# A change to a kernel

A Trainium2 kernel in Tile for eight cores. Each change is traced through the code before it is run; then its result is given, and at the end why.

## The inputs

From the reference program:

~~~python
D_MODEL = 1024
BATCH = 1
SEQ = 256
DEPTH = 2
N_MIXERS = 2
CHUNK = 128
PLE_DIM = 256
LN_EPS = 1e-5
ALPHA = (2 * DEPTH) ** 0.25
BETA = (8 * DEPTH) ** -0.25
GM_HALF = 3 * D_MODEL
GM_GROUPS = 8
GM_GROUP_DIM = GM_HALF // GM_GROUPS
ML_INNER = 2 * D_MODEL
ML_HEADS = 4
ML_HEAD_DIM = ML_INNER // ML_HEADS
ML_CONV = 4
ML_QKV_BLOCK = 4
ML_NBLOCKS = ML_INNER // ML_QKV_BLOCK
D_FF = -(-8 * D_MODEL // (3 * 256)) * 256
N_A = (DEPTH + 1) // 2
N_B = DEPTH // 2
kernel_name = "hybrid_gmlp_mlstm_deepnorm_trunk"
~~~

The reference program's inputs, by name, type and shape, before any split over the cores:

~~~text
x: bfloat16 [1, 256, 1024]
p: bfloat16 [2, 1, 256, 256]
gm_w_in: bfloat16 [1, 1024, 6144]
gm_ln_g: bfloat16 [1, 3072]
gm_ln_b: bfloat16 [1, 3072]
gm_w_s: bfloat16 [1, 8, 128, 128]
gm_b_s: bfloat16 [1, 8, 128]
gm_w_out: bfloat16 [1, 3072, 1024]
ml_w_in: bfloat16 [1, 1024, 4096]
ml_conv_w: bfloat16 [1, 4, 2048]
ml_conv_b: bfloat16 [1, 2048]
ml_w_q: bfloat16 [1, 512, 4, 4]
ml_w_k: bfloat16 [1, 512, 4, 4]
ml_w_v: bfloat16 [1, 512, 4, 4]
ml_w_gates: bfloat16 [1, 6144, 8]
ml_b_gates: bfloat16 [1, 8]
ml_skip: bfloat16 [1, 2048]
ml_norm_g: bfloat16 [1, 4, 512]
ml_w_out: bfloat16 [1, 2048, 1024]
ln1_g: bfloat16 [2, 1024]
ln1_b: bfloat16 [2, 1024]
ln2_g: bfloat16 [2, 1024]
ln2_b: bfloat16 [2, 1024]
ffn_w_gate: bfloat16 [2, 1024, 2816]
ffn_w_up: bfloat16 [2, 1024, 2816]
ffn_w_down: bfloat16 [2, 2816, 1024]
ple_w_proj: bfloat16 [2, 256, 1024]
ple_w_gate: bfloat16 [2, 1024, 1024]
ple_b_gate: bfloat16 [2, 1024]
~~~

## The kernel

This version passes the check below. Parts that the changes do not touch are left out, as marked.

~~~python
import concourse.bass as bass
from concourse import mybir
from concourse.masks import make_identity
G = [list(range(8))]
C8 = ("core_a", "core_b", "hbm")
C4 = ("core_a", "core_b")
AF = mybir.ActivationFunctionType
ALU = mybir.AluOpType
BF = mybir.dt.bfloat16
F32 = mybir.dt.float32
I32 = mybir.dt.int32
ET = mybir.EngineType
AX = mybir.AxisListType
ALPHA = float((2 * 2) ** 0.25)
EPS = 1e-5
# ... lines 16 to 38 left out
        self.eng, self.dur, self.fn, self.name = eng, dur, fn, name
        self.deps = [d for d in deps if d is not None]
        self.alloc, self.tbl, self.bias, self.idx = alloc, tbl, bias, idx
        self.users, self.handle, self.start, self.end = [], None, None, None
        self.slots = []
class Slot:
    def __init__(self, tag):
        self.tag, self.users, self.last = tag, [], {}
class Plan:
# ... lines 48 to 50 left out
    def op(self, eng, dur, fn, deps=(), name="", alloc=None, uses=(), tbl=None, bias=0.0):
        o = Op(eng, dur, fn, deps, name, alloc, tbl, bias, len(self.ops))
        o.slots = ([alloc] if alloc is not None else []) + list(uses)
        for u in o.slots:
            u.users.append(o)
        for d in o.deps:
            d.users.append(o)
        self.ops.append(o)
        return o
# ... lines 60 to 74 left out
        free = dict(t0)
# ... lines 76 to 164 left out
    def emit(self, load):
# ... lines 166 to 168 left out
        for o in sorted(self.ops, key=lambda o: (when(o), o.idx)):
            if o.eng in ("L", "LG"):
# ... lines 171 to 173 left out
                load(o.eng, o.fn, a.handle if a is not None else None)
# ... lines 175 to 178 left out
            past.append(o)
def kernel(tc, ins, outs):
    nc = tc.nc
    out = outs[0][0]
    PE, V, A, GP, SP = nc.tensor, nc.vector, nc.scalar, nc.gpsimd, nc.sync
    pid = SP.partition_id()
# ... lines 185 to 193 left out
    def act(n):
        return 0.06 + n * 0.00083
    with tc.sbuf_pool(name="cst", bufs=1) as cst, tc.sbuf_pool(name="wk", bufs=1) as wk, \
            tc.psum_pool(name="pp", bufs=1) as pbig:
        def big(name, shape=(128, 512), dt=F32):
            return pbig.tile(list(shape), dt, name=name, tag="big", bufs=5)
        def yps(name):
            return big(name)
        def lnps(name, c):
            return pbig.tile([128, 320], F32, name=name, tag=f"ln{c}", bufs=1)
        xin = [wk.tile([128, 1024], BF, name=f"xin{c}", tag=f"rv{c}", bufs=2) for c in range(2)]
        A.dma_start(out=xin[0][:], in_=ins["x"][0, 0:128, :])
        A.dma_start(out=xin[1][:], in_=ins["x"][0, 128:256, :])
# ... lines 207 to 209 left out
        A.preload_act_table(AF.Gelu_apprx_tanh)
        gw = ins["gm_w_in"][0].rearrange("(k p) n -> p k n", p=128)
        wv = cst.tile([128, 8, 384], BF, name="wv", tag="wv")
        wu = cst.tile([128, 8, 384], BF, name="wu")
        for hh in range(2):
            SP.dma_start(out=wv[:, 4 * hh:4 * hh + 4, :], in_=gw[:, 4 * hh:4 * hh + 4, bass.ds(pid * 384 + 3072, 384)])
        for hh in range(2):
            SP.dma_start(out=wu[:, 4 * hh:4 * hh + 4, :], in_=gw[:, 4 * hh:4 * hh + 4, bass.ds(pid * 384, 384)])
        idf = cst.tile([128, 128], F32, name="idf")
        make_identity(nc, idf[:])
        GP.dma_start(out=wsin[:], in_=ins["gm_w_s"][0, 0])
        GP.dma_start(out=vra[0:3, :], in_=ins["gm_ln_g"][0].rearrange("(k p) -> k p", p=128))
        GP.dma_start(out=vra[3:6, :], in_=ins["gm_ln_b"][0].rearrange("(k p) -> k p", p=128))
        GP.dma_start(out=bsrow[:], in_=ins["gm_b_s"][0])
        idb = cst.tile([128, 128], BF, name="idb")
        V.tensor_copy(idb[:], idf[:])
# ... lines 226 to 230 left out
        GP.memset(mhalf[:], -0.5)
        zer = cst.tile([128, 128], F32, name="zer")
        GP.memset(zer[:], 0.0)
        s16 = cst.tile([128, 16], BF, name="s16")
        s16f = cst.tile([128, 16], F32, name="s16f")
        V.reduce_sum(s16f[:], idf[:].rearrange("p (r t) -> p t r", t=16), axis=AX.X)
        V.tensor_copy(s16[:], s16f[:])
        tri = cst.tile([128, 128], BF, name="tri")
        GP.memset(tri[:], 1.0)
        GP.affine_select(out=tri[:], in_=tri[:], compare_op=ALU.is_ge, fill=0.0, base=0,
                         pattern=[[1, 128]], channel_multiplier=-1)
        warm = pbig.tile([128, 512], F32, name="warm", tag="warm", bufs=1)
        def spin(n):
            for _ in range(n):
                i = PE.matmul(warm[:], ones1[:], ones1[:].unsqueeze(1).to_broadcast([128, 4, 128]), start=True, stop=True)
# ... lines 246 to 248 left out
        for i, nm in enumerate(("ln1_g", "ln1_b", "ln2_g", "ln2_b", "ple_b_gate")):
            GP.dma_start(out=vrb[16 * i:16 * i + 16, :], in_=ins[nm].rearrange("l (k p) -> (l k) p", p=128))
        wgu = [cst.tile([128, 8, 2, 384], BF, name=f"wgu{l}") for l in range(2)]
        wdn = [cst.tile([128, 3, 1024], BF, name=f"wdn{l}") for l in range(2)]
        wpg = [cst.tile([128, 8, 1024], BF, name=f"wpg{l}", tag="wpg") for l in range(2)]
        wpp = [cst.tile([128, 2, 1024], BF, name=f"wpp{l}", tag="wpp") for l in range(2)]
        wxm = cst.tile([128, 8, 512], BF, name="wxm")
        wz = cst.tile([128, 8, 256], BF, name="wz")
        woutw = cst.tile([128, 3, 1024], BF, name="woutw", tag="wo")
        wmo = cst.tile([128, 3, 1024], BF, name="wmo", tag="wo")
        for l in range(2):
# ... lines 260 to 269 stand in the diff
        vrc = cst.tile([20, 128], BF, name="vrc")
        cbrow = cst.tile([128, 512], BF, name="cbrow")
        GP.memset(cbrow[:], 0.0)
        raw = cst.tile([128, 3, 4, 4], BF, name="raw")
        bgc = cst.tile([8, 1], BF, name="bgc")
        wgt = cst.tile([128, 3, 4, 8], BF, name="wgt")
        pown = [cst.tile([32, 256], BF, name=f"pown{l}") for l in range(2)]
        pidg = GP.partition_id()
        hpk = cst.tile([128, 256], BF, name="hpk")
        hbk, cgk, cbk = (cst.tile([128, 256], F32, name=n) for n in ("hbk", "cgk", "cbk"))
        gtk, btk, pbk = (cst.tile([128, 256], BF, name=n) for n in ("gtk", "btk", "pbk"))
        gbb = cst.tile([128, 8, 2, 32], BF, name="gbb")
        j32 = cst.tile([128, 32], F32, name="j32")
# ... lines 283 to 288 stand in the diff
        smallB, smallC, loads_gate, loads_p = [], [], [], [[], []]
        smallC.append(ld(vrc[0:2, :], ins["ml_skip"][0].rearrange("(k p) -> k p", p=128), 0.03, bias=15.0))
        smallC.append(ld(vrc[2:4, :], ins["ml_norm_g"][0, 0].rearrange("(k p) -> k p", p=128), 0.03, bias=15.0))
        smallC.append(ld(vrc[4:20, :], ins["ml_conv_w"][0].rearrange("j (t p) -> (j t) p", p=128), 0.03, bias=15.0))
        l_cb = ld(cbrow[0:1, :], ins["ml_conv_b"][:, :], 0.03, bias=15.0)
        l_raw = [ld(raw[:, i, :, :], ins[nm][0].rearrange("(t n) c d -> (n c) t d", t=4), 0.22, bias=15.0)
                 for i, nm in enumerate(("ml_w_q", "ml_w_k", "ml_w_v"))]
        l_bg = ld(bgc[:], ins["ml_b_gates"].rearrange("a g -> g a"), 0.03, bias=15.0)
        for i in range(3):
            loads_gate.append(ld(wgt[:, i, :, :], ins["ml_w_gates"][0, bass.ds((pidg // 2) * 512 + 2048 * i, 512), :].rearrange("(t p) g -> p t g", p=128), 0.22, bias=10.0))
        for l in range(2):
            for c in range(2):
                loads_p[l].append(ld(pown[l][c * 16:c * 16 + 16, :], ins["p"][l, 0, bass.ds(pidg * 16 + c * 128, 16), :], 0.03, bias=15.0))
        l_tok = [ld(t[32 * j:32 * j + 32, :], ins[nm][1:2, 256 * j:256 * j + 256].to_broadcast([32, 256]), 0.05, bias=3.0)
                 for t, nm in ((gtk, "ln2_g"), (btk, "ln2_b"), (pbk, "ple_b_gate")) for j in range(4)]
        go = ins["gm_w_out"][0].rearrange("(k p) n -> p k n", p=128)
        l_wout = [ld(woutw[:, k, :], go[:, k, :], 0.77) for k in range(3)]
        l_gu, l_dn, l_pp, l_pg = [[], []], [[], []], [[], []], [[], []]
        def ld_ffn(l):
            for nm, j in (("ffn_w_gate", 0), ("ffn_w_up", 1)):
                src = ins[nm][l].rearrange("(k p) n -> p k n", p=128)
                for hh in range(4):
                    l_gu[l].append(ld(wgu[l][:, 2 * hh:2 * hh + 2, j, 0:352], src[:, 2 * hh:2 * hh + 2, :], 0.55))
            for k in range(2):
                l_dn[l].append(ld(wdn[l][:, k, :], ins["ffn_w_down"][l, k * 128:k * 128 + 128, :], 0.77))
            l_dn[l].append(ld(wdn[l][0:96, 2, :], ins["ffn_w_down"][l, 256:352, :], 0.58))
        def ld_ple(l, deps_p=(), deps_g=()):
            src = ins["ple_w_proj"][l].rearrange("(k p) n -> p k n", p=128)
            for k in range(2):
                l_pp[l].append(ld(wpp[l][:, k, :], src[:, k, :], 0.77, deps_p))
            src = ins["ple_w_gate"][l].rearrange("(k p) n -> p k n", p=128)
            for k in range(8):
                l_pg[l].append(ld(wpg[l][:, k, :], src[:, k, :], 0.77, deps_g))
# ... lines 322 to 325 left out
        for hh in range(4):
            ks = slice(2 * hh, 2 * hh + 2)
            l_xm.append(ld(wxm[:, ks, :], mlw[:, ks, bass.ds((pid // 2) * 512, 512)], 0.77))
        for hh in range(2):
            ks = slice(4 * hh, 4 * hh + 4)
            l_z.append(ld(wz[:, ks, :], mlw[:, ks, bass.ds(pid * 256 + 2048, 256)], 0.77))
        ld_ffn(1)
        def load(eng, io, anchor):
            d = (SP if eng == "L" else GP).dma_start(out=io[0], in_=io[1])
# ... lines 335 to 338 left out
        def send(stream, dst, src, dur, deps, name, **kw):
            def fn():
                with tc.collective(replica_groups=G, shared_outs=[dst], sems=1, stream=stream) as cc:
                    (recv,) = cc.sems
                    inc = cc.remote_dma_broadcast_einops(dst, src, remote_sem=recv, **kw)
                    cc.wait_inc(recv, inc, acquire=[dst])
            return op("X", dur, fn, deps, name)
        def bc(col):
            return col.unsqueeze(2).to_broadcast([128, 8, 16])
        def bt(t):
            return t.unsqueeze(1).to_broadcast([128, 8, 16])
# ... lines 350 to 353 left out
        def rsqrt(dep, v, shape, nm, bias=0.0, pow_=False):
            y = wk.tile(shape, F32, name=f"rs_y{nm}")
            if pow_:
                return y, op("P", 0.5, lambda: GP.tensor_tensor(y[:], v, mhalf[:, 0:shape[1]], op=ALU.pow), dep if isinstance(dep, list) else [dep], bias=bias)
            a = wk.tile(shape, F32, name=f"rs_a{nm}")
            o = dep
            for dur, fn in (
                    (0.08, lambda: V.tensor_scalar(y[:].bitcast(I32), v.bitcast(I32), -0.5, RS_M, op0=ALU.mult, op1=ALU.add)),
                    (0.09, lambda: V.scalar_tensor_tensor(a[:], y[:], RS_0, y[:], op0=ALU.mult, op1=ALU.mult)),
                    (0.08, lambda: V.tensor_mul(a[:], a[:], v)),
                    (0.09, lambda: V.scalar_tensor_tensor(a[:], a[:], -RS_1, a[:], op0=ALU.add, op1=ALU.mult)),
                    (0.09, lambda: V.scalar_tensor_tensor(y[:], a[:], RS_2, y[:], op0=ALU.add, op1=ALU.mult))):
# ... lines 366 to 368 left out
        V.tensor_scalar(alid[:, 0, :], idf[:], ALPHA, None, op0=ALU.mult)
        V.scalar_tensor_tensor(alid[:, 1, :], idf[:], ALPHA, alid[:, 0, :], op0=ALU.mult, op1=ALU.subtract)
# ... lines 371 to 375 left out
        W_S, W_A, W_V, W_B, W_U, W_G = (arrives(t) for t in (6.6, 8.6, 5.7, 10.0, 8.2, 12.0))
        smallB.append(W_B)
# ... lines 378 to 380 left out
        ln1g = [vecB[:, l * 8:l * 8 + 8] for l in range(2)]
        ln1b = [vecB[:, 16 + l * 8:16 + l * 8 + 8] for l in range(2)]
# ... lines 383 to 385 left out
        def pe_t(name, n, src, dst, deps, idn=None):
            sl = Slot("big")
            h = {}
            def f():
                h["t"] = big(name, (128, 128), BF)
                return PE.transpose(h["t"][:, 0:n], src[0:n, :], idb[0:n, 0:n])
            a = op("PE", 0.08, f, deps, name, alloc=sl)
            return op("V", 0.2, lambda: V.tensor_copy(dst[:, 0:n], h["t"][:, 0:n]), [a], uses=[sl])
# ... lines 394 to 401 left out
        sl = Slot("big")
        a = op("PE", 0.08, f_wst, [W_S], alloc=sl)
        o_wsT = op("V", 0.2, lambda: V.tensor_mul(wsT[:], h0["wst"][:], tri[:]), [a], uses=[sl])
        def f_w1p():
            h0["w1p"] = big("w1p", (128, 2, 128))
            PE.matmul(h0["w1p"][:, 0, :], ones1[:], wsT[:], start=True, stop=True)
            return PE.matmul(h0["w1p"][:, 1, :], ones1[0:1, :], bsrow[:], start=True, stop=True)
        sl = Slot("big")
        a = op("PE", 0.2, f_w1p, [o_wsT, W_A], alloc=sl)
        b_ = op("V", 0.2, lambda: V.tensor_copy(bsrep[:], h0["w1p"][:, 1, :]), [a], uses=[sl])
        o_cadd = [op("V", 0.26, lambda m=m: V.scalar_tensor_tensor(cadd[:, m, :], h0["w1p"][:, 0, :], vecA[:, 3 + m:4 + m], bsrep[:], op0=ALU.mult, op1=ALU.add),
                     [b_, o_vecA], uses=[sl]) for m in range(3)]
        o_vecB = pe_t("vtb", 80, vrb, vecB, smallB)
# ... lines 415 to 441 stand in the diff
        crow2 = [cst.tile([128, 128], BF, name=f"crow2{l}") for l in range(2)]
        mxt = [cst.tile([128, 8, 16], BF, name=f"mx{c}") for c in range(2)]
        for t in crow2 + mxt:
            GP.memset(t[:], 0.0)
        cbias = [cst.tile([128, 8], F32, name=f"cbias{l}") for l in range(2)]
        gb2 = [cst.tile([128, 8, 2], BF, name=f"gb2{l}") for l in range(2)]
        cc8 = [cst.tile([128, 8], F32, name=f"cc8{l}") for l in range(2)]
        hb = [cst.tile([128, 8, 32], F32, name=f"hb{l}") for l in range(2)]
        def set_hp(l):
            h = {}
            s1, s2 = Slot("big"), Slot("big")
            pT = cst.tile([128, 2, 32], BF, name=f"pT{l}")
            def f1():
                h["pt"] = big(f"ppt{l}", (128, 2, 32), BF)
                for k in range(2):
                    i = PE.transpose(h["pt"][:, k, :], pown[l][:, k * 128:(k + 1) * 128], idb[0:32, 0:32])
                return i
            a = op("PE", 0.15, f1, loads_p[l], alloc=s1)
            a = op("V", 0.12, lambda: V.tensor_copy(pT[:], h["pt"][:]), [a], uses=[s1])
            def f2():
                h["pp"] = big(f"ppp{l}", (128, 8, 32))
                for m in range(8):
                    for k in range(2):
                        i = PE.matmul(h["pp"][:, m, :], wpp[l][:, k, m * 128:(m + 1) * 128], pT[:, k, :], start=(k == 0), stop=(k == 1))
                return i
            mm = op("PE", 0.4, f2, [a] + l_pp[l], alloc=s2)
            o = op("V", 0.33, lambda: V.tensor_scalar(hp[l][:], h["pp"][:], 0.5, None, op0=ALU.mult), [mm], uses=[s2])
            return mm, op("V", 0.33, lambda: V.tensor_add(hb[l][:], hp[l][:], ln2b[l].unsqueeze(2).to_broadcast([128, 8, 32])), [o, o_vecB])
        def set_crow2(l):
            h = {}
            s1, s2 = Slot("big"), Slot("big")
            a1 = op("V", 0.09, lambda: V.tensor_copy(gb2[l][:, :, 0], ln2g[l]), [o_vecB])
            a2 = op("V", 0.09, lambda: V.tensor_copy(gb2[l][:, :, 1], ln2b[l]), [o_vecB])
            a = None
            for q in range(4):
                def f1(q=q):
# ... lines 478 to 483 left out
                a = op("PE", 0.4, f1, [a1, a2] + l_pg[l] if q == 0 else [a], alloc=s1 if q == 0 else None, uses=[] if q == 0 else [s1])
            b = op("V", 0.09, lambda: V.tensor_scalar(cc8[l][:], h["c"][:, :, 0], -1.0, None, op0=ALU.mult), [a], uses=[s1])
            b2 = op("V", 0.09, lambda: V.tensor_add(cbias[l][:], h["c"][:, :, 1], pleb[l]), [a], uses=[s1])
            def f2():
                h["t"] = big(f"cct{l}", (8, 128))
                return PE.transpose(h["t"][:], cc8[l][:], idf[:])
            a = op("PE", 0.15, f2, [b], alloc=s2)
            return [b2, op("V", 0.2, lambda: V.tensor_copy(crow2[l][0:8, :], h["t"][:]), [a], uses=[s2])], b2
# ... lines 492 to 495 left out
        GP.memset(gw2[:], 0.0)
# ... lines 497 to 503 left out
        GP.memset(sel2[:], 0.0)
        gallt = [cst.tile([128, 128], F32, name=f"gall{c}") for c in range(2)]
        for c in range(2):
            GP.memset(gallt[c][:], 0.0)
        o_m32 = op("V", 0.2, lambda: V.reduce_sum(m32[:], idf[:].rearrange("p (n d) -> p n d", d=4), axis=AX.X))
        o_sg = op("V", 0.14, lambda: V.reduce_sum(selg[:], idf[0:64, 0:64].rearrange("p (r g) -> p g r", g=8), axis=AX.X))
        o_sel = [op("V", 0.14, lambda j=j: V.tensor_copy(sel2[0:64, j, :], selg[:, bass.ds(headv + 4 * j, 1)].to_broadcast([64, 128])), [o_sg, W_G]) for j in range(2)]
        o_bd = [[op("V", 0.2, lambda i=i, t=t: V.tensor_tensor(
            bd[:, i, t, :].rearrange("p (n d) -> p n d", d=4), raw[:, i, t, :].unsqueeze(1).to_broadcast([128, 32, 4]),
            m32[:].unsqueeze(2).to_broadcast([128, 32, 4]), op=ALU.mult), [l_raw[i], o_m32]) for t in range(4)] for i in range(3)]
        a = op("V", 0.09, lambda: V.reduce_sum(wbf[:], raw[:, 2, :, :], axis=AX.X), [l_raw[2]])
        o_wbar = op("V", 0.09, lambda: V.tensor_scalar(wbar[:], wbf[:], 1.0 / 512.0, None, op0=ALU.mult), [a])
        o_dg = [[op("A", 0.29, lambda j=j, t=t: A.activation(dg[:, j, t, :], idb[:], AF.Copy, scale=vecC[:, 4 + j * 4 + t:5 + j * 4 + t]), [o_vecC])
                 for t in range(4)] for j in range(4)]
        o_bdT = []
        for i in range(3):
            h = {}
            sl = Slot("big")
            def f(i=i, h=h):
                h["t"] = big(f"bdt{i}", (128, 4, 128), BF)
                for t in range(4):
                    r = PE.transpose(h["t"][:, t, :], bd[:, i, t, :], idb[:])
                return r
# ... lines 527 to 546 left out
        o_gw2 = op("V", 0.14, lambda: V.tensor_scalar(gw2[:, :, :, 0:8], hq["g"][:], 0.5, None, op0=ALU.mult), [a], uses=[sl])
        o_bg8 = op("V", 0.09, lambda: V.tensor_scalar(bg8[:], bgc[:], 0.125, None, op0=ALU.mult), [l_bg])
# ... lines 549 to 567 left out
                    e.append(op("V", v1(352), lambda n=n, lo=lo, hi=hi: V.tensor_copy(ysb[:, lo:hi], h[n][:, 0:hi - lo]), [a], uses=[sl], bias=BIAS[c]))
# ... lines 569 to 571 left out
        def ln_core(c, nm, ysb, e, hl, o_hl, g):
            B = BIAS[c]
            rv = wk.tile([128, 1024], BF, name=f"rv{nm}{c}", tag=f"rv{c}", bufs=2)
            d = {}
            sl = d["sl"] = Slot(f"ln{c}")
            def res():
# ... lines 578 to 604 left out
            a = op("V", 0.09, lambda: V.scalar_tensor_tensor(v[:], d["p"][:, 144:160], EPS, mq[:], op0=ALU.add, op1=ALU.subtract), [a, d["o_mu"]], uses=[sl], bias=B)
# ... lines 606 to 608 left out
        def ln_full(c, nm, d, g, b, after=(), out_bf=False, out=None):
            x = wk.tile([128, 8, 16], F32, name=f"xf{nm}{c}", tag=f"xf{c}", bufs=2)
            o = op("V", 0.2, lambda: V.tensor_sub(x[:], d["y3"](), bt(d["mu"][:])), [d["o_mu"]], uses=[d["sl"]])
            o = op("V", 0.2, lambda: V.tensor_mul(x[:], x[:], bc(g)), [o])
            o = op("V", 0.2, lambda: V.tensor_mul(x[:], x[:], bt(d["rs"][:])), [o, d["o_rs"]])
            y = wk.tile([128, 8, 16], BF, name=f"xb{nm}{c}", tag=f"xb{c}", bufs=2) if out_bf else x
            o = op("V", 0.2, lambda: V.tensor_add(y[:] if out is None else out, x[:], b), [o] + list(after))
            return y, o
        xTt = [wk.tile([128, 8, 128], BF, name=f"xT{c}", tag=f"xg{c}", bufs=2) for c in range(2)]
        def xtrans(c):
            res = []
# ... lines 620 to 623 left out
                def f(h=h, hf=hf):
                    h["t"] = big(f"xtp{c}{hf}", (128, 4, 128), BF)
                    for k in range(4):
                        i = PE.transpose(h["t"][:, k, :], xin[c][:, (4 * hf + k) * 128:(4 * hf + k + 1) * 128], idb[:])
                    return i
                a = op("PE", 0.3, f, [], f"xtr{c}", alloc=sl, bias=BIAS[c])
                if hf:
                    res.append(op("V", 0.33, lambda ks=ks, h=h: V.tensor_copy(xTt[c][:, ks, :], h["t"][:]), [a], uses=[sl], bias=BIAS[c]))
# ... lines 632 to 634 left out
        def gmlp(c):
# ... lines 636 to 653 left out
            o_hl = op("V", 0.14, lambda: V.tensor_copy(hl[:], xT[:, :, bass.ds(pidv * 16, 16)]), o_x)
# ... lines 655 to 667 left out
            o_cu = op("V", 0.27, lambda: V.tensor_mul(cu[:], cadd[:], ug[:]), [a] + o_cadd)
            mv = wk.tile([128, 2], F32, name=f"mv{c}")
# ... lines 670 to 674 left out
            a = op("V", 0.39, lambda: V.tensor_scalar(vn[:], vg[:], mv[:, 0:1], rs[:], op0=ALU.subtract, op1=ALU.mult), [a], bias=B)
            hT = wk.tile([128, 3, 128], BF, name=f"hT{c}", tag=f"w2{c}")
            tmp = wk.tile([128, 3, 128], BF, name=f"gtmp{c}")
# ... lines 678 to 683 left out
            a = op("V", 0.47, lambda: V.tensor_mul(tmp[:], s["psv"][:], ugg[:]), [a] + o_ugg, uses=[sp], bias=B)
            a = op("V", 0.27, lambda: V.tensor_add(hT[:], tmp[:], cu[:]), [a, o_cu], bias=B)
            ysb, e = proj(c, "gm", [a], hT, woutw, l_wout, 3)
            ln1(c, 0, ysb, e, hl, o_hl)
        def ln1(c, l, ysb, e, hl, o_hl):
# ... lines 689 to 695 left out
            sg = s["sg"] = wk.tile([128, 8, 24], F32, name=f"sg{nm}{c}", tag=f"sg{c}")
            b1 = op("V", 0.07, lambda: V.tensor_copy(st[0:32, 16:24].bitcast(BF), d["mu"][0:32, :]), [d["o_mu"]])
            b2 = op("V", 0.07, lambda: V.tensor_copy(st[:, 0:16], d["rs"][:]), [d["o_rs"]], bias=B)
            b3 = op("V", 0.08, lambda: V.tensor_mul(st[32:64, 16:24].bitcast(BF), d["v"][32:64, :], d["rs"][32:64, :]), [d["o_rs"]], bias=B)
            s["o_sg"] = send(f"t{c}", sg[:], st[:], 0.09, [b1, b2, b3, O_ST[l][c]], f"st{nm}{c}", repeat="R p f -> S p R f")
            s["hl"], s["o_hl"] = ln_full(c, nm, d, ln1g[l], bc(ln1b[l]), out_bf=True, out=None if l == 0 else hl2[:, :, 16 * c:16 * c + 16])
        def ffn_ple(l, c):
            s = state[c]
            B = BIAS[c]
            xgt, sg = s["xg"], s["sg"]
# ... lines 706 to 708 left out
            sl = [Slot("big"), Slot("big")]
            def mm(j, m):
                def f():
                    if m == 0:
                        s[f"pf{j}"] = big(f"pf{l}{c}{j}", (128, 3, 128))
                    p_ = s[f"pf{j}"]
                    for k in range(8):
                        i = PE.matmul(p_[:, m, :], wgu[l][:, k, j, m * 128:(m + 1) * 128], xgt[:, :, k, :], start=(m == 0 and k == 0), stop=False)
                    return i
                return f
            def mms(j, deps):
                a = op("PE", 0.49, mm(j, 0), deps, f"gu{j}{l}{c}0", alloc=sl[j], bias=B)
                for m in (1, 2):
                    a = op("PE", 0.49, mm(j, m), [a], f"gu{j}{l}{c}{m}", uses=[sl[j]], bias=B)
                return a
            def mc(j):
                def f():
                    for m in range(3):
                        i = PE.matmul(s[f"pf{j}"][:, m, :], crow[l][:, j, m * 128:(m + 1) * 128], sg[:, :, 16:24].bitcast(BF), start=False, stop=(m == 2))
                    return i
                return f
            rsv = lambda: sg[:, :, 0:16].unsqueeze(1).to_broadcast([128, 3, 8, 16])
            q4 = lambda t: t[:].rearrange("p m (r t) -> p m r t", t=16)
            p0 = mms(0, [s["o_xg"], o_crow[l][0]] + l_gu[l][0:4])
            p1 = mms(1, [p0, s["o_xg"], o_crow[l][1]] + l_gu[l][4:8])
            c0 = op("PE", 0.2, mc(0), [p0, s["o_sg"], o_crow[l][0]], f"cg{l}{c}", uses=[sl[0]], bias=B + 2)
            c1 = op("PE", 0.2, mc(1), [p1, s["o_sg"], o_crow[l][1]], f"cu{l}{c}", uses=[sl[1]], bias=B)
            a = op("V", 0.47, lambda: V.tensor_tensor(q4(s["pf0"]), q4(s["pf0"]), rsv(), op=ALU.mult), [c0], uses=[sl[0]], bias=B)
            a = s["lastsilu"] = op("A", act(384), lambda: A.activation(hs[:], s["pf0"][:], AF.Silu), [a], uses=[sl[0]], tbl="silu", bias=B)
            b = op("V", 0.47, lambda: V.tensor_tensor(q4(hu), q4(s["pf1"]), rsv(), op=ALU.mult), [c1], uses=[sl[1]], bias=B)
            a = op("V", 0.27, lambda: V.tensor_mul(hh[:], hs[:], hu[:]), [a, b], bias=B)
            ysb, e = proj(c, f"f{l}", [a], hh, wdn[l], l_dn[l], 3, rows=[128, 128, 96])
            if l == 1:
                rv = s["rv"] = wk.tile([128, 1024], BF, name=f"rvf1{c}", tag=f"rv{c}", bufs=2)
                s["o_rv"] = send(f"s{c}", rv[:], ysb[:], 0.73, e, f"a2af1{c}", rearrange="R (S t) f -> S (R t) f")
# ... lines 744 to 746 left out
            sp = Slot("big")
            rg = d["rg"]
            o_g = None
            for q in range(4):
# ... lines 751 to 757 left out
                o_g = op("PE", 0.4, gmm, [d["o_rg"]] + o_c2[l] + l_pg[l] if q == 0 else [o_g], f"ple{l}{c}{q}", alloc=sp if q == 0 else None,
                         uses=[] if q == 0 else [sp], bias=B)
            mx = mxt[c]
            o_mx = op("V", 0.2, lambda: V.tensor_tensor(mx[0:8], d["mu"][0:8, :].unsqueeze(1).to_broadcast([8, 8, 16]),
                                                       idf[0:8, 0:8].unsqueeze(2).to_broadcast([8, 8, 16]), op=ALU.mult), [d["o_mu"]])
# ... lines 763 to 765 left out
            t = wk.tile([128, 8, 16], F32, name=f"pt{l}{c}", tag=f"pt{c}")
            a = op("V", 0.2, lambda: V.tensor_mul(t[:], s["gp"][:], bt(d["rs"][:])), [o_g, d["o_rs"]], uses=[sp], bias=B)
            a = op("V", 0.2, lambda: V.tensor_add(t[:], t[:], bc(cbias[l][:])), [a], bias=B)
            a = op("A", 0.16, lambda: A.activation(t[:], t[:], AF.Tanh, scale=0.5), [a], tbl="silu", bias=B)
            xf, o_xf = ln_full(c, nm, d, ln2g[l], hb[l][:, :, c * 16:c * 16 + 16], [o_hp[l]])
            o_h = o_xf
            a = op("V", 0.2, lambda: V.tensor_mul(t[:], t[:], hp[l][:, :, c * 16:c * 16 + 16]), [a, o_hp[l]], bias=B)
            x3b = wk.tile([128, 8, 16], BF, name=f"x3b{l}{c}")
            o3 = op("V", 0.2, lambda: V.tensor_add(x3b[:], t[:], xf[:]), [a, o_h], bias=B)
            s["hl"], s["o_hl"] = x3b, o3
            xg = s["xg"] = wk.tile([128, 8, 8, 16], BF, name=f"xgp{c}", tag=f"xg{c}", bufs=2)
            s["o_xg"] = send(f"g{c}", xg[:], x3b[:], 0.73, [o3], f"agp{c}", repeat="R p k t -> S p R k t")
        def tok_setup():
            h = {}
            pT = cst.tile([128, 2, 32], BF, name="pT1")
            s1, s2, s3 = Slot("big"), Slot("big"), Slot("big")
            def f1():
                h["pt"] = big("ppt1", (128, 2, 32), BF)
# ... lines 784 to 800 stand in the diff
                def f3(q=q):
                    if q == 0:
                        h["c"] = big("ccp1", (128, 2, 256))
                    for k in range(4 * (q % 2), 4 * (q % 2) + 4):
# ... lines 805 to 815 stand in the diff
            o_c, o_j = o_tok
            hls = [state[c]["o_hl"] for c in range(2)]
            sf = [Slot("ln0"), Slot("ln1")]
            st_, sz_, sm_ = Slot("big"), Slot("big"), Slot("big")
            o_fr = []
            for q in range(2):
                def fres(q=q):
                    h[q] = lnps(f"lnpf1{q}", q)
                    return PE.matmul(h[q][:, 0:128], alid[:, 0, :], hl2[:, 4 * q:4 * q + 4, :].rearrange("p k t -> p (k t)"), start=True, stop=False)
                o_fr.append(op("PE", 0.1, fres, hls, alloc=sf[q]))
            def tres():
                h["t"] = big("tkp", (128, 256))
                for i in range(2):
                    for k in (0, 2, 4, 6, 1, 3, 5, 7):
                        j = k // 2
                        r = PE.matmul(h["t"][32 * j:32 * j + 32, (k % 2) * 128:(k % 2) * 128 + 128], hl2[:, k, :], alid[:, i, :],
                                      start=(i == 0 and k % 2 == 0), stop=False, tile_position=(0, 32 * j))
                return r
            o_tr = op("PE", 0.9, tres, hls, "tres", alloc=st_)
            def fsm(c, q, last):
                def f():
                    for k in range(4):
                        r = PE.matmul(h[q][:, k * 32 + 16 * c:k * 32 + 16 * c + 16], state[c]["rv"][:, (4 * q + k) * 128:(4 * q + k + 1) * 128], s16[:], start=False, stop=False)
                    if last:
                        r = PE.matmul(h[q][:, 0:128], alid[:, 1, :], hl2[:, 4 * q:4 * q + 4, :].rearrange("p k t -> p (k t)"), start=False, stop=True)
                    return r
                return f
            def tsm(c):
                def f():
                    for j in range(4):
                        r = PE.matmul(h["t"][32 * j:32 * j + 32, :], ssel[:, c, :], state[c]["rv"][:, 256 * j:256 * j + 256], start=False, stop=(c == 1), tile_position=(0, 32 * j))
                    return r
                return f
            rv = [state[c]["o_rv"] for c in range(2)]
            o_f0 = [op("PE", 0.17, fsm(0, q, False), [rv[0], o_fr[q]], "fsm0", uses=[sf[q]]) for q in range(2)]
            o_t0 = op("PE", 0.3, tsm(0), [rv[0], o_tr, o_ssel], "tsm0", uses=[st_])
            o_f1 = [op("PE", 0.2, fsm(1, q, True), [rv[1], o_f0[q]], "fsm1", uses=[sf[q]]) for q in range(2)]
            o_t1 = op("PE", 0.3, tsm(1), [rv[1], o_t0], "tsm1", uses=[st_])
            rg = wk.tile([128, 8, 32], BF, name="rgf1")
            o_rg = [op("V", 0.2, lambda q=q: V.tensor_mul(rg[:, 4 * q:4 * q + 4, :], h[q][:, 0:128].rearrange("p (k t) -> p k t", t=32),
                                                         ln2g[1][:, 4 * q:4 * q + 4].unsqueeze(2).to_broadcast([128, 4, 32])), [o_f1[q]], uses=[sf[q]]) for q in range(2)]
            a = None
            for q in range(2):
                def gz(q=q):
                    if q == 0:
                        h["z"] = big("zkp", (128, 256))
                    for k in range(4 * q, 4 * q + 4):
                        for j in range(4):
                            r = PE.matmul(h["z"][32 * j:32 * j + 32, :], rg[:, k, :], wpg[1][:, k, 256 * j:256 * j + 256], start=(k == 0), stop=(k == 7), tile_position=(0, 32 * j))
                    return r
# ... lines 866 to 908 stand in the diff
            xgt = s["xg"]
            o_xg = s["o_xg"]
            cs = slice(3 + c * 128, 3 + c * 128 + 128)
            sgt = Slot("big")
            o_xm, o_xcs = [], []
            xc = s["xc"] = wk.tile([128, 4, 128], BF, name=f"xc{c}")
            for hf in range(2):
                sx = Slot("big")
# ... lines 917 to 924 left out
                eng, fe = ("V", V.tensor_copy) if hf == 0 else ("A", A.copy)
                o_xm.append(op(eng, 0.34 if hf == 0 else 0.28, lambda h=h, hf=hf, fe=fe: fe(xm[:, 2 * hf:2 * hf + 2, cs], h["x"][:]), [a], uses=[sx], bias=B))
            s["o_xm"] = o_xm
            prev = state[0]["o_xm"]
            for hf in range(2):
                sc = Slot("big")
# ... lines 931 to 940 left out
                o_xcs.append(op("A", act(256), lambda h=h, hf=hf: A.activation(xc[:, 2 * hf:2 * hf + 2, :], h["c"][:], AF.Silu), [a], uses=[sc], tbl="silu", bias=B))
# ... lines 942 to 952 left out
            a = op("V", 0.2, lambda: V.tensor_scalar(gs[:], s["pg"][0:8, :], bg8[:], None, op0=ALU.add), [a, o_bg8], uses=[sgt], bias=B)
            s["o_gall"] = send(f"t{c}", gall[0:64, :], gs[:], 0.09, [a], f"gall{c}", repeat="R g t -> S (R g) t")
            vvt = s["vv"] = wk.tile([128, 512], BF, name=f"vv{c}")
# ... lines 956 to 961 left out
            sq, sv, sz_, sm = Slot("big"), Slot("big"), Slot("big"), Slot("big")
# ... lines 963 to 984 left out
            s["o_q"] = op("A", 0.48, lambda: A.copy(qT[:], s["pq"][:]), [a], uses=[sq])
            a0 = op("PE", 0.1, vmean, o_xm + [o_wbar], alloc=sm)
            a0 = op("V", 0.07, lambda: V.tensor_copy(vmn[:], s["pvm"][:]), [a0], uses=[sm])
            a = op("PE", 0.3, vmm, o_xm + o_bd[2] + [a0], alloc=sv)
            s["o_vv"] = op("V", 0.6, lambda: V.tensor_scalar(vvt[:], s["pvv"][:].rearrange("p a b -> p (a b)"), vmn[:], None, op0=ALU.subtract), [a, a0], uses=[sv])
            a = op("PE", 1.1, zmm, [o_xg] + l_z, f"zmm{c}", alloc=sz_)
            zb = s["zb"] = wk.tile([128, 2, 128], BF, name=f"zb{c}")
            s["o_zb"] = op("A", act(256), lambda: A.copy(zb[:], s["pz"][:]), [a], uses=[sz_])
            s["z"] = (sz, sz_, sk, ga, sb_)
            s["o_sk"] = [op("V", 0.2, lambda t=t: V.tensor_scalar(sk[:, t, :], xc[:, bass.ds(halfv * 2 + t, 1), :].rearrange("p a b -> p (a b)"), vecC[:, t:t + 1], None, op0=ALU.mult),
                            o_xcs + [o_vecC]) for t in range(2)]
        def mlstm_z(c):
            s = state[c]
            sz, sz_, sk, ga, sb_ = s["z"]
# ... lines 999 to 1015 left out
            o_scm = [op("V", 0.2, lambda: V.tensor_mul(scm[:, c, :], s["psc"][:, c, :], tri[:]), [a], uses=[ssc])]
            if c:
                o_scm.append(op("V", 0.2, lambda: V.tensor_copy(scm[:, 0, :], s["psc"][:, 0, :]), [a], uses=[ssc]))
# ... lines 1019 to 1038 left out
            o = op("V", 0.2, lambda: V.scalar_tensor_tensor(lf[:], s["pr"][:, 1, :], 0.0, e1[:], op0=ALU.min, op1=ALU.subtract), [o], uses=[spr], bias=B)
            o_b = s["o_b"] = op("V", 0.33, lambda: V.tensor_tensor_scan(br[:], lf[:], zer[:], 0.0 if c == 0 else pb["br"][:, 127:128], op0=ALU.add, op1=ALU.add),
                                [o] + ([pb["o_b"]] if c else []), bias=B)
            o_a = op("V", 0.2, lambda: V.tensor_sub(ar[:], s["pr"][:, 0, :], br[:]), [o_b], uses=[spr], bias=B)
# ... lines 1043 to 1056 left out
                o_sd.append(op("V", 0.14, lambda i=i: V.tensor_mul(sd[i][:], scm[:, i, :], ex[i][:]), [o] + o_scm, bias=B))
            o_mt = op("V", 0.2, lambda: V.tensor_add(mt[:], br[:], mr[:]), [o_m])
# ... lines 1059 to 1079 left out
            a = op("V", 0.07, lambda: V.tensor_scalar(den[:], s["pcol"][:, 2:3], -1.0, mc[:], op0=ALU.mult, op1=ALU.max), [o_den, o_mc], uses=[scl], bias=B)
            a = op("V", 0.07, lambda: V.tensor_tensor(den[:], den[:], s["pcol"][:, 2:3], op=ALU.max), [a], uses=[scl], bias=B)
            a = op("V", 0.07, lambda: V.scalar_tensor_tensor(den[:], den[:], EPS, den[:], op0=ALU.mult, op1=ALU.mult), [a], bias=B)
            a = op("V", 0.07, lambda: V.scalar_tensor_tensor(hv[:], ssq[:], 1.0 / 512.0, den[:], op0=ALU.mult, op1=ALU.add), [a, o_sq], bias=B)
            rs, a = rsqrt(a, hv[:], [128, 1], f"hn{c}", bias=B, pow_=True)
            o_hn = op("V", 0.34, lambda: V.tensor_copy(hn[:], s["pn"][:, bass.ds(halfv * 256, 256)]), [o_num, o_sq], uses=[spn], bias=B)
            a = op("V", 0.1, lambda: V.tensor_scalar(drs[:], idb[:], rs[:], None, op0=ALU.mult), [a], bias=B)
# ... lines 1087 to 1089 left out
        def mlstm_c(c):
# ... lines 1091 to 1100 left out
            o1 = wk.tile([128, 2, 128], BF, name=f"o1{c}")
            o2 = wk.tile([128, 3, 128], BF, name=f"o2{c}", tag=f"w2{c}")
            a = op("V", 0.34, lambda: V.tensor_mul(o1[:], s["pt"][:], s["ga"][:]), [a] + s["o_ga"], uses=[spt], bias=B)
            a = op("V", 0.2, lambda: V.tensor_add(o2[:, 0:2, :], o1[:], s["sb"][:]), [a, s["o_sb"]], bias=B)
# ... lines 1105 to 1119 left out
        o_ssel = op("V", 0.09, lambda: V.tensor_copy(ssel[:, 0, 0:16], s16[:]), [W_G])
        o_ssel = op("V", 0.09, lambda: V.tensor_copy(ssel[:, 1, 16:32], s16[:]), [o_ssel])
# ... lines 1122 to 1141 left out
~~~

## The check

Each version is built for the chip and then run in the instruction-level simulator with its race detector on. The run must end, and the outputs must be finite and agree with the reference within bounds. A version can fail by a data race, a semaphore race, a deadlock, NaN or inf, wrong values, a read of memory that it has not written, or a refusal by the build. The simulator fills memory that was never written with NaN and refuses most reads of bytes that still belong to an earlier tile. Tile gives a tile its slot at its first write; tiles of one tag take their slots in the order in which the code first writes them, while other ready work may be reordered; a deadlock over slots is found when the kernel is built.

## Change 1, to the kernel above

~~~diff
--- before.py
+++ after.py
@@ -260,10 +260,9 @@
             GP.memset(wgu[l][:, :, :, 352:384], 0.0)
         xm = cst.tile([128, 4, 3 + 256], BF, name="xm")
         GP.memset(xm[:, :, 0:3], 0.0)
-        gbz = [cst.tile([128, 8, 2], BF, name=f"gbz{l}") for l in range(2)]
-        cpad = [cst.tile([128, 3, 128], F32, name=f"cpad{j}") for j in range(2)]
-        for j in range(2):
-            GP.memset(cpad[j][:], 0.0)
+        gbz = [cst.tile([128, 8, 4], BF, name=f"gbz{l}") for l in range(2)]
+        for l in range(2):
+            GP.memset(gbz[l][:], 0.0)
         stt = [cst.tile([128, 24], F32, name=f"st{c}") for c in range(2)]
         for c in range(2):
             GP.memset(stt[c][:], 0.0)
@@ -283,6 +282,9 @@
         jm = cst.tile([128, 128], F32, name="jm")
         ssel = cst.tile([128, 2, 32], BF, name="ssel")
         GP.memset(ssel[:], 0.0)
+        epsc = cst.tile([128, 3], F32, name="epsc")
+        GP.memset(epsc[:, 0:2], 0.0)
+        GP.memset(epsc[:, 2:3], EPS)
         W_H = op("WH", 0.0, lambda: None)
         def ld(o, i, dur, deps=(), bias=0.0):
             return op("LG" if bias else "L", dur * 1.04, (o, i), list(deps) + ([W_H] if bias else []), bias=bias)
@@ -415,27 +417,22 @@
         o_vecC = pe_t("vtc", 20, vrc, vecC, smallC)
         crow = [cst.tile([128, 2, 384], BF, name=f"crow{l}") for l in range(2)]
         def set_crow(l):
-            a1 = op("V", 0.09, lambda: V.tensor_scalar(gbz[l][:, :, 0], ln1g[l], -1.0, None, op0=ALU.mult), [o_vecB])
-            a2 = op("V", 0.09, lambda: V.tensor_copy(gbz[l][:, :, 1], ln1b[l]), [o_vecB])
+            a1 = op("V", 0.09, lambda: V.tensor_scalar(gbz[l][:, :, 0], ln1g[l], -1.0 / 32.0, None, op0=ALU.mult), [o_vecB])
+            a2 = op("V", 0.09, lambda: V.tensor_scalar(gbz[l][:, :, 1], ln1b[l], 1.0 / 32.0, None, op0=ALU.mult), [o_vecB])
             res = []
             for j in range(2):
-                s1, s2 = Slot("big"), Slot("big")
+                s1 = Slot("big")
                 h = {}
-                def f(j=j, h=h):
-                    h["t"] = big(f"crp{l}{j}", (128, 3, 2))
-                    for m in range(3):
-                        for k in range(8):
-                            i = PE.matmul(h["t"][:, m, :], wgu[l][:, k, j, m * 128:(m + 1) * 128], gbz[l][:, k, :], start=(k == 0), stop=(k == 7))
-                    return i
-                def ft(j=j, h=h):
-                    h["u"] = big(f"cru{l}{j}", (128, 3, 128))
-                    for m in range(3):
-                        i = PE.transpose(h["u"][:, m, :], cpad[j][:, m, :], idf[:])
-                    return i
-                a = op("PE", 0.6, f, [a1, a2] + l_gu[l][4 * j:4 * j + 4], alloc=s1)
-                a = op("V", 0.08, lambda j=j, h=h: V.tensor_copy(cpad[j][:, :, 0:33:32], h["t"][:]), [a], uses=[s1])
-                a = op("PE", 0.5, ft, [a], alloc=s2)
-                res.append(op("A", act(384), lambda j=j, h=h: A.copy(crow[l][:, j, :], h["u"][:].rearrange("p a b -> p (a b)")), [a], uses=[s2]))
+                a = None
+                for q in range(4):
+                    def f(j=j, h=h, q=q):
+                        if q == 0:
+                            h["t"] = big(f"crp{l}{j}", (128, 384))
+                        for k in (2 * q, 2 * q + 1):
+                            i = PE.matmul(h["t"][:], gbz[l][:, k, :].unsqueeze(2).to_broadcast([128, 4, 32]), wgu[l][:, k, j, :], start=(k == 0), stop=(k == 7))
+                        return i
+                    a = op("PE", 0.4, f, [a1, a2, W_G] + l_gu[l][4 * j:4 * j + 4] if q == 0 else [a], alloc=None if q else s1, uses=[s1] if q else [])
+                res.append(op("A", act(384), lambda j=j, h=h: A.copy(crow[l][:, j, :], h["t"][:]), [a], uses=[s1]))
             return res
         o_crow = [set_crow(0), set_crow(1)]
         hp = [cst.tile([128, 8, 32], F32, name=f"hp{l}") for l in range(2)]
@@ -784,17 +781,17 @@
                 for k in range(2):
                     i = PE.transpose(h["pt"][:, k, :], pown[1][:, k * 128:(k + 1) * 128], idb[0:32, 0:32])
                 return i
-            a = op("PE", 0.15, f1, loads_p[1], alloc=s1)
-            a = op("V", 0.12, lambda: V.tensor_copy(pT[:], h["pt"][:]), [a], uses=[s1])
+            a = op("PE", 0.15, f1, loads_p[1], alloc=s1, bias=8.0)
+            a = op("V", 0.12, lambda: V.tensor_copy(pT[:], h["pt"][:]), [a], uses=[s1], bias=8.0)
             def f2():
                 h["pp"] = big("ppp1", (128, 256))
                 for k in range(2):
                     for j in range(4):
                         i = PE.matmul(h["pp"][32 * j:32 * j + 32, :], pT[:, k, :], wpp[1][:, k, 256 * j:256 * j + 256], start=(k == 0), stop=(k == 1), tile_position=(0, 32 * j))
                 return i
-            mm = op("PE", 0.5, f2, [a] + l_pp[1], alloc=s2)
-            o1 = op("V", 0.34, lambda: V.tensor_scalar(hpk[:], h["pp"][:], 0.5, None, op0=ALU.mult), [mm], uses=[s2])
-            o2 = op("V", 0.34, lambda: V.scalar_tensor_tensor(hbk[:], h["pp"][:], 0.5, btk[:], op0=ALU.mult, op1=ALU.add), [mm] + l_tok, uses=[s2])
+            mm = op("PE", 0.5, f2, [a] + l_pp[1], alloc=s2, bias=8.0)
+            o1 = op("V", 0.34, lambda: V.tensor_scalar(hpk[:], h["pp"][:], 0.5, None, op0=ALU.mult), [mm], uses=[s2], bias=8.0)
+            o2 = op("V", 0.34, lambda: V.scalar_tensor_tensor(hbk[:], h["pp"][:], 0.5, btk[:], op0=ALU.mult, op1=ALU.add), [mm] + l_tok, uses=[s2], bias=8.0)
             g1 = [op("V", 0.2, lambda i=i, t=t: V.tensor_copy(gbb[:, :, i, :], t.unsqueeze(2).to_broadcast([128, 8, 32])), [o_vecB]) for i, t in enumerate((ln2g[1], ln2b[1]))]
             a = None
             for q in range(4):
@@ -805,11 +802,11 @@
                         for j in range(4):
                             i = PE.matmul(h["c"][32 * j:32 * j + 32, q // 2, :], gbb[:, k, q // 2, :], wpg[1][:, k, 256 * j:256 * j + 256], start=(k == 0), stop=(k == 7), tile_position=(0, 32 * j))
                     return i
-                a = op("PE", 0.6, f3, g1 + l_pg[1] if q == 0 else [a], alloc=s3 if q == 0 else None, uses=[] if q == 0 else [s3])
-            o3 = op("V", 0.34, lambda: V.tensor_copy(cgk[:], h["c"][:, 0, :]), [a], uses=[s3])
-            o4 = op("V", 0.34, lambda: V.tensor_add(cbk[:], h["c"][:, 1, :], pbk[:]), [a] + l_tok, uses=[s3])
+                a = op("PE", 0.6, f3, g1 + l_pg[1] if q == 0 else [a], alloc=s3 if q == 0 else None, uses=[] if q == 0 else [s3], bias=8.0)
+            o3 = op("V", 0.34, lambda: V.tensor_copy(cgk[:], h["c"][:, 0, :]), [a], uses=[s3], bias=8.0)
+            o4 = op("V", 0.34, lambda: V.tensor_add(cbk[:], h["c"][:, 1, :], pbk[:]), [a] + l_tok, uses=[s3], bias=8.0)
             j1 = op("V", 0.2, lambda: V.reduce_sum(j32[:], idf[:].rearrange("p (r t) -> p t r", t=32), axis=AX.X))
-            j2 = op("V", 0.2, lambda: V.tensor_scalar(jm[:].rearrange("p (r t) -> p r t", t=32), j32[:].unsqueeze(1).to_broadcast([128, 4, 32]), -0.25, None, op0=ALU.mult), [j1])
+            j2 = op("V", 0.2, lambda: V.tensor_scalar(jm[:].rearrange("p (r t) -> p r t", t=32), j32[:].unsqueeze(1).to_broadcast([128, 4, 32]), 0.25, None, op0=ALU.mult), [j1])
             return [o1, o2, o3, o4], j2
         def tail():
             h = {}
@@ -866,43 +863,49 @@
                 a = op("PE", 0.55, gz, [o_rg[q]] + l_pg[1] + ([a] if q else []), f"gz{q}", alloc=None if q else sz_, uses=[sz_] if q else [])
             o_z = a
             bs = wk.tile([128, 6], F32, name="tbs")
-            mv = wk.tile([128, 2], F32, name="tmv")
-            nmu = wk.tile([128, 1], F32, name="tnmu")
+            mv = wk.tile([128, 3], F32, name="tmv")
+            mn = wk.tile([128, 2], F32, name="tmn")
+            nmu = mn[:, 0:1]
             vv = wk.tile([128, 1], F32, name="tvv")
             a = op("V", 0.34, lambda: V.bn_stats(bs[:], h["t"][:]), [o_t1], uses=[st_])
-            a = op("V", 0.1, lambda: V.bn_aggr(mv[:], bs[:]), [a])
-            a = op("V", 0.07, lambda: V.scalar_tensor_tensor(mv[:, 1:2], mv[:, 0:1], mv[:, 0:1], mv[:, 1:2], op0=ALU.mult, op1=ALU.add), [a])
-            def comb():
-                h["m"] = big("tmp", (128, 2))
-                return PE.matmul(h["m"][:], jm[:], mv[:], start=True, stop=True)
-            a = op("PE", 0.25, comb, [a, o_j], "comb", alloc=sm_)
-            o_nmu = op("V", 0.07, lambda: V.tensor_copy(nmu[:], h["m"][:, 0:1]), [a], uses=[sm_])
-            a = op("V", 0.07, lambda: V.scalar_tensor_tensor(vv[:], nmu[:], nmu[:], h["m"][:, 1:2], op0=ALU.mult, op1=ALU.add), [o_nmu], uses=[sm_])
-            a = op("V", 0.07, lambda: V.tensor_scalar(vv[:], vv[:], -1.0, EPS, op0=ALU.mult, op1=ALU.add), [a])
+            a = op("V", 0.1, lambda: V.bn_aggr(mv[:, 1:3], bs[:]), [a])
+            b = op("A", 0.1, lambda: A.mul(mv[:, 0:1], mv[:, 1:2], -1.0), [a])
+            a = op("V", 0.07, lambda: V.scalar_tensor_tensor(mv[:, 2:3], mv[:, 1:2], mv[:, 1:2], mv[:, 2:3], op0=ALU.mult, op1=ALU.add), [a])
+            def comb0():
+                h["m"] = big("tmp", (128, 3))
+                return PE.matmul(h["m"][:], jm[:], epsc[:], start=True, stop=False)
+            o_e = op("PE", 0.25, comb0, [o_j, o_t1], alloc=sm_)
+            a = op("PE", 0.25, lambda: PE.matmul(h["m"][:], jm[:], mv[:], start=False, stop=True), [a, b, o_e], "comb", uses=[sm_])
+            o_nmu = op("V", 0.07, lambda: V.tensor_copy(mn[:], h["m"][:, 0:2]), [a], uses=[sm_])
+            a = op("V", 0.07, lambda: V.scalar_tensor_tensor(vv[:], mn[:, 0:1], mn[:, 1:2], h["m"][:, 2:3], op0=ALU.mult, op1=ALU.add), [o_nmu], uses=[sm_])
             rs, o_rs = rsqrt(a, vv[:], [128, 1], "tl", pow_=True)
             z1 = wk.tile([128, 256], F32, name="tz1")
             xa = wk.tile([128, 256], F32, name="txa")
             xf = wk.tile([128, 256], BF, name="txf")
             th = wk.tile([128, 256], BF, name="tth")
             x3 = wk.tile([128, 256], BF, name="tx3")
-            a = op("V", 0.34, lambda: V.scalar_tensor_tensor(z1[:], cgk[:], nmu[:], h["z"][:], op0=ALU.mult, op1=ALU.add), [o_z, o_nmu] + o_c, uses=[sz_])
+            a = op("V", 0.34, lambda: V.scalar_tensor_tensor(z1[:], cgk[:], nmu, h["z"][:], op0=ALU.mult, op1=ALU.add), [o_z, o_nmu] + o_c, uses=[sz_])
             a = op("V", 0.34, lambda: V.scalar_tensor_tensor(z1[:], z1[:], rs[:], cbk[:], op0=ALU.mult, op1=ALU.add), [a, o_rs])
             a = op("A", act(256), lambda: A.activation(th[:], z1[:], AF.Tanh, scale=0.5), [a], tbl="silu")
-            b = op("V", 0.34, lambda: V.scalar_tensor_tensor(xa[:], h["t"][:], nmu[:], gtk[:], op0=ALU.add, op1=ALU.mult), [o_nmu] + l_tok, uses=[st_])
+            b = op("V", 0.34, lambda: V.scalar_tensor_tensor(xa[:], h["t"][:], nmu, gtk[:], op0=ALU.add, op1=ALU.mult), [o_nmu] + l_tok, uses=[st_])
             b = op("V", 0.34, lambda: V.scalar_tensor_tensor(xf[:], xa[:], rs[:], hbk[:], op0=ALU.mult, op1=ALU.add), [b, o_rs] + o_c)
             a = op("V", 0.2, lambda: V.tensor_mul(th[:], th[:], hpk[:]), [a])
             a = op("V", 0.2, lambda: V.tensor_add(x3[:], th[:], xf[:]), [a, b])
-            og = cst.tile([128, 8, 256], BF, name="og", tag="wv")
-            ov = out.rearrange("(c r t) (j f) -> j c t r f", c=2, r=8, j=4)
             for q in range(2):
-                ps = slice(64 * q, 64 * q + 64)
-                x = send(f"s{q}", og[ps], x3[ps], 0.73, [a], f"ago{q}", repeat="R p f -> S p R f")
-                def put(q=q):
-                    for j in (2 * q, 2 * q + 1):
-                        for c in range(2):
-                            eng = SP if c else A
-                            eng.dma_start(out=ov[j, c], in_=og[32 * j + 16 * c:32 * j + 16 * c + 16])
-                op("O", 2.0, put, [x], f"out{q}")
+                og = wk.tile([128, 1024], BF, name=f"og{q}", tag=f"rv{q}", bufs=2)
+                for u in range(2):
+                    cols = slice(512 * u, 512 * u + 512)
+                    def gather(q=q, og=og, u=u, cols=cols):
+                        with tc.collective(replica_groups=G, shared_outs=[og[:, cols]], sems=1, stream=f"{'sg'[u]}{q}") as cc:
+                            (recv,) = cc.sems
+                            inc = 0
+                            for j in (2 * u, 2 * u + 1):
+                                inc += cc.remote_dma_broadcast_einops(og[:, 256 * j:256 * j + 256], x3[32 * j + 16 * q:32 * j + 16 * q + 16, :], remote_sem=recv, repeat="R t f -> S (R t) f")
+                            cc.wait_inc(recv, inc, acquire=[og[:, cols]])
+                    x = op("X", 0.37, gather, [a], f"ago{q}{u}")
+                    def put(q=q, og=og, cols=cols):
+                        SP.dma_start(out=out[128 * q:128 * q + 128, cols], in_=og[:, cols])
+                    op("O", 0.5, put, [x], f"out{q}{u}")
         def mlstm_a(c):
             s = state[c]
             B = BIAS[c]
~~~

### Trace

1. The hunks in order.
- Hunk 1: `gbz` grows to [128,8,4] BF with a GpSimd memset; `cpad` is removed.
- Hunk 2: new `epsc` [128,3] F32, columns 0:2 set to 0, column 2 to EPS.
- Hunk 3: `set_crow` scales by ∓1/32, uses `gbz` broadcast as the stationary operand, accumulates in one "big" tile [128,384]; the transpose and `s2` go.
- Hunks 4, 5: `bias=8.0` on `tok_setup` ops; the factor of `jm` goes from -0.25 to +0.25.
- Hunk 6: tail statistics through `mv` [128,3], `mn`, `comb0`; `og` moves to tag `rv{q}` (bufs=2), with four gathers on streams s0, g0, s1, g1 and four output DMAs on SP.

2. Values of the new `crow`. A matmul computes lhsT.T @ rhs. lhsT is `gbz[l][:, k, :]` broadcast to [128,4,32], so column index = 32·a + i, a in 0..3. Output row 32a+i = Σ_k Σ_p gbz[p,k,a]·wgu[p,k,j,n]. Rows 0..31 hold -(g·W)/32, rows 32..63 hold (b·W)/32, rows 64..127 hold 0 from the memset. The old form, `cpad[j][:, :, 0:33:32]` transposed, gave row 0 = -g·W, row 32 = b·W, all other rows 0. Scaling by 1/32 is a power of two and exact in bf16.

3. Does the consumer's moving operand hold the same value on all 32 rows? `mc` contracts `crow[l][:, j, ...]` with `sg[:, :, 16:24].bitcast(BF)`. The writes are `st[0:32, 16:24].bitcast(BF)` ← `d["mu"][0:32, :]` and `st[32:64, 16:24]` ← `v*rs` on rows 32:64. `mu` is used as `bt(d["mu"][:])` against feature-partition data in `ln_full`, and `rs` likewise, so both are replicated over partitions per token. `v` comes from `d["p"][:, 144:160]` and `mq` over all partitions and produces `rs`. Sum over 32 rows of (-gW/32)·mu = -gW·mu, as before; the same holds for b. Rows 64..127 of `st`: `stt` is memset to 0 whole, and 0·0 = 0. The matmul reads all 128 rows of `sg` in both versions, so no new bytes are read there.

4. Accumulation in `crp`: q=0 issues k=0 (start), 1; q=1 k=2,3; q=3 k=6,7 (stop). 384 fp32 = 1536 B, within one 2 KiB bank. One start, on all four quadrants. Other matmuls between the q ops write other live tiles, and two live tiles never share a bank. The moving operand `wgu[l][:, k, j, :]` covers columns 0:352 from DMA (`l_gu[l][4j:4j+4]`) and 352:384 from `GP.memset(wgu[l][:, :, :, 352:384], 0.0)`. Every byte has a writer.

5. Slot pressure: `s1` is held across four PE ops plus the copy, while `s2` is gone. The slot accounting of `Plan` is left out. The printed `set_crow2` and `f3` chains hold a slot in the same `alloc`/`uses` form; inputs of all four ops are deps of q=0, so the chain cannot stall on a later producer once allocated. `W_G` is defined before this point.

6. Is the stationary operand with step 0 legal? The Trainium skill page "TensorE: Matmul & The Clock Gate" gives a column step range for fast weight load of -1,023 to 1,024, which includes 0, but does not say whether a two-level pattern [1,4],[0,32] is accepted. Evidence in the code: `spin` broadcasts only the moving operand, and `gbb` and `sel2` materialise their broadcasts by copy before serving as operands. The builder's check is not printed; this stays an open risk of refusal.

7. Order of `gbz` writes: the memset covers the whole tile, then `a1`, `a2` write columns 0 and 1 on VectorE. The memset is traced first, as the planned ops are emitted later, and Tile tracks the write-after-write. Columns 2, 3 stay 0.

8. Tail statistics. `bn_aggr(mv[:, 1:3], bs)` gives mean m_p, var v_p for each 256-wide quarter. `A.mul` sets mv0 = -m_p. The VectorE op sets mv2 = m_p² + v_p. ScalarE reads column 1 and writes column 0; VectorE reads 1, 2 and writes 2; no write overlaps the other's access, and both follow `bn_aggr`. `jm[p, r·32+t] = 0.25·[p mod 32 = t]`, four partitions per column. `comb0` gives (0, 0, 4·0.25·EPS = EPS) with start=True over 128 partitions, columns 0:3. `comb` adds with start=False onto set bits: (-μ, μ, E[x²]+EPS). `mn` = (-μ, μ); vv = (-μ)·μ + E[x²] + EPS = var + EPS. The old result was -(μ² - E[x²]) + EPS, the same. `nmu` = -μ keeps its sign, and `jm` has no other printed user. The stt has one PSUM tensor input; both matmul operands are F32 as before.

9. "big" slots in the tail: `tkp`, `tmp`, `zkp` live together, 3 of 5. `comb0` waits on `o_t1`, so `tmp` is taken somewhat earlier; its release needs only `bn_*`, `A.mul`, `comb`, none of which takes a slot.

10. Output mapping. `x3` partition = 32j + 16c + t, free f of quarter j (from `hl2[:, :, 16c:16c+16]` and `tres`). Token row = 128c + 16R + t. q=0,u=0: j=0 sends `x3[0:16]` to `og0[:, 0:256]`, partition (R t); j=1 sends `x3[32:48]` to 256:512. q=1,u=1: j=3 sends `x3[112:128]` to `og1[:, 768:1024]`. `out[128q + 16R + t, cols]` matches the old `(c r t) (j f)` view. The four puts cover disjoint regions, and each half of `og` is fully written before its put, through `acquire=[og[:, cols]]`.

11. Semaphores: two broadcasts share `recv`, and the wait is for their sum `inc`, so it is met only when both have landed from all senders. Streams s0, g0, s1, g1 already exist. Could the gather run with bytes still in use? Tag `rv{q}` earlier holds `xin`, the `ln_core` tiles and `rvf1{q}`. `og{q}` takes the slot other than `rvf1{q}`'s or a released one. Every reader of `rvf1` (`fsm`, `tsm`) precedes `x3` by data. Across cores, `og[:, cols]` is declared in `shared_outs`, the line that lets the collective hold remote senders until the receiver's slot is free. The u=1 half is its own collective with its own declaration.

12. Is a sliced `shared_outs` new? `gall[0:64, :]` and `og[ps]` were partition slices; a column slice, with sub-slices as destinations and two broadcasts in one collective, is a new form. Its acceptance lies in unprinted builder code. DMA sources starting at partition 16 are addressed through dim 0.

13. Space: `cpad` frees 3072 B per partition; the `wv` tag falls from 6144 B to the same 6144 B (og was 4096 B); `og` is 2048 B, equal to the `rv` size. No growth. The `bias=8.0` edits alter emission order, and Tile regenerates waits.

14. Weighing. No printed line shows a race, unwritten read or wrong value. The open risks are a refusal of the broadcast stationary operand (step 6) and of the column-sliced collective (step 12), then a slot deadlock from the new order. The riskiest new access is the remote write into `og` in a reused `rv` slot, closed by `shared_outs=[og[:, cols]]` and `cc.wait_inc(recv, inc, ...)`. The forecast is a pass.

Verdict before the run: it passes the check (chance of passing: 62 in 100).

### Result

The version was refused by the build.

~~~text
AssertionError: matmul: the stationary operand (lhsT) lowers to [[32, 128], [1, 4], [0, 32]], which must be a [K, M] pattern with exactly one free dimension (got 3 dims including the partition dim); slice or rearrange lhsT so its free dims merge (the compiler back end: "RHS AP can only have one free dimension")
~~~

## Trying a fix

Step 6 left this open. The printed lhsT, `gbz[l][:, k, :].unsqueeze(2).to_broadcast([128, 4, 32])`, is the message's [[32, 128], [1, 4], [0, 32]]; steps 1 and 0 cannot merge. The repair stores the copies for the 64 live rows, and zeroes `crow` below them.

~~~diff
--- before.py
+++ after.py
@@ -261,7 +261,5 @@
         xm = cst.tile([128, 4, 3 + 256], BF, name="xm")
         GP.memset(xm[:, :, 0:3], 0.0)
-        gbz = [cst.tile([128, 8, 4], BF, name=f"gbz{l}") for l in range(2)]
-        for l in range(2):
-            GP.memset(gbz[l][:], 0.0)
+        gbz = [cst.tile([128, 8, 64], BF, name=f"gbz{l}") for l in range(2)]
         stt = [cst.tile([128, 24], F32, name=f"st{c}") for c in range(2)]
         for c in range(2):
@@ -417,7 +415,9 @@
         o_vecC = pe_t("vtc", 20, vrc, vecC, smallC)
         crow = [cst.tile([128, 2, 384], BF, name=f"crow{l}") for l in range(2)]
+        for t in crow:
+            GP.memset(t[:], 0.0)
         def set_crow(l):
-            a1 = op("V", 0.09, lambda: V.tensor_scalar(gbz[l][:, :, 0], ln1g[l], -1.0 / 32.0, None, op0=ALU.mult), [o_vecB])
-            a2 = op("V", 0.09, lambda: V.tensor_scalar(gbz[l][:, :, 1], ln1b[l], 1.0 / 32.0, None, op0=ALU.mult), [o_vecB])
+            a1 = op("V", 0.2, lambda: V.tensor_scalar(gbz[l][:, :, 0:32], ln1g[l].unsqueeze(2).to_broadcast([128, 8, 32]), -1.0 / 32.0, None, op0=ALU.mult), [o_vecB])
+            a2 = op("V", 0.2, lambda: V.tensor_scalar(gbz[l][:, :, 32:64], ln1b[l].unsqueeze(2).to_broadcast([128, 8, 32]), 1.0 / 32.0, None, op0=ALU.mult), [o_vecB])
             res = []
             for j in range(2):
@@ -428,10 +428,10 @@
                     def f(j=j, h=h, q=q):
                         if q == 0:
-                            h["t"] = big(f"crp{l}{j}", (128, 384))
+                            h["t"] = big(f"crp{l}{j}", (64, 384))
                         for k in (2 * q, 2 * q + 1):
-                            i = PE.matmul(h["t"][:], gbz[l][:, k, :].unsqueeze(2).to_broadcast([128, 4, 32]), wgu[l][:, k, j, :], start=(k == 0), stop=(k == 7))
+                            i = PE.matmul(h["t"][:], gbz[l][:, k, :], wgu[l][:, k, j, :], start=(k == 0), stop=(k == 7))
                         return i
                     a = op("PE", 0.4, f, [a1, a2, W_G] + l_gu[l][4 * j:4 * j + 4] if q == 0 else [a], alloc=None if q else s1, uses=[s1] if q else [])
-                res.append(op("A", act(384), lambda j=j, h=h: A.copy(crow[l][:, j, :], h["t"][:]), [a], uses=[s1]))
+                res.append(op("A", act(384), lambda j=j, h=h: A.copy(crow[l][0:64, j, :], h["t"][:]), [a], uses=[s1]))
             return res
         o_crow = [set_crow(0), set_crow(1)]
~~~

The stationary operand becomes [128, 64] with one free dimension of step 1. Rows 0 to 31 and 32 to 63 keep the two scaled sums, and the memset of `crow` supplies zeros for rows 64 to 127. Both `gbz` tiles take 2048 bytes per partition, against the 3072 that `cpad` freed. What weighs most is a fault hidden so far: the column-sliced collectives of the tail, or a slot deadlock from the changed order. Chance of passing: 77 in 100.

The patched version passed the check.

The run confirms the patch as a whole, including the column-sliced gathers; the patched version was not run on a chip. No run tested the memset of `crow` alone. The patch cures the fault. Its memset of `crow` also covers rows 0 to 63, so the copies that overwrite those rows must follow it; only rows 64 to 127 needed the zeros. It gives up the small `gbz` and the zero rows made by the matmul. Slicing both operands of `mc` to rows 0 to 63 would have replaced the memset.

## Why change 1 failed

The deciding rule comes from the build's message: the stationary operand of a matmul must be a [K, M] pattern with exactly one free dimension. A repeat under a stepped column adds a second one. Before the change `set_crow` used `wgu[l][:, k, j, m * 128:(m + 1) * 128]` as the stationary operand, one contiguous run of columns, and `gbz[l][:, k, :]` as the moving one, so the rule was met.

On a chip. The build refuses this version, so no program exists and nothing reaches a chip.

The trace in hindsight. Step 6 reached the faulty operand and wrote its pattern correctly, "[1,4],[0,32]", then left it: "this stays an open risk of refusal". It tested the fast-weight-load step range, which concerns the step value, and raised, without settling it, whether two unmerged free dims are legal for lhsT. Step 14 listed the risk first and still concluded "The forecast is a pass", assuming acceptance although no line closed it.

Step 6 also held part of the evidence. Every other printed stationary operand of a matmul has one free dim, such as `gbb[:, k, q // 2, :]`, where `gbb` is a broadcast first copied into a real tile. Multi-dim patterns such as `xgt[:, :, k, :]` and the broadcast in `spin` appear only as the moving operand.

Step 9 is wrong that the release of `tmp` needs only `bn_*`, `A.mul` and `comb`: the copy into `mn` and the op that writes `vv` also read `h["m"]` with `uses=[sm_]`. Neither takes a "big" slot, so the slip has no bearing on the refusal. The second risk, the column-sliced `shared_outs=[og[:, cols]]` of step 12, is left as it was in the patched version, which passed the check.

To carry over. When a change passes a broadcast or multi-axis view as the stationary operand of `PE.matmul`, write out its [step, count] pairs and check that the free dims merge into exactly one. A step-0 dim under a stepped dim does not merge; copy such a view into a real tile first.
